# A change to a kernel

A Trainium2 kernel in raw Bass. Each change is traced through the code before it is run; then its result is given, and at the end why.

## The inputs

From the reference program:

~~~python
D_MODEL = 2048
BATCH = 1
SEQ = 256
DEPTH = 1
N_MIXERS = 3
EPS = 1e-6
SB_HEADS = 16
SB_HEAD_DIM = D_MODEL // SB_HEADS
SB_WIDTH = SB_HEADS * SB_HEAD_DIM
Q_BLOCK = 128
GM_CHUNK = 128
GM_GROUPS = 16
GM_WIDTH = D_MODEL
GM_GROUP_DIM = GM_WIDTH // GM_GROUPS
SSD_INNER = 2 * D_MODEL
SSD_HEAD_DIM = 64
SSD_HEADS = SSD_INNER // SSD_HEAD_DIM
SSD_GROUPS = 8
SSD_HPG = SSD_HEADS // SSD_GROUPS
SSD_STATE = 128
SSD_CONV = 4
SSD_CHUNK = 128
SSD_CONV_DIM = SSD_INNER + 2 * SSD_GROUPS * SSD_STATE
SSD_PROJ = SSD_INNER + SSD_CONV_DIM + SSD_HEADS
MLP_HIDDEN = 4 * D_MODEL
N_A = len(range(0, DEPTH, N_MIXERS))
N_B = len(range(1, DEPTH, N_MIXERS))
N_C = len(range(2, DEPTH, N_MIXERS))
DEPTH_2 = 2
MIX = D_MODEL
D_MLA = MIX // 2
D_CONV = MIX - D_MLA
N_HEADS = 8
NOPE_DIM = 128
ROPE_DIM = 64
V_DIM = D_MLA // N_HEADS
QK_DIM = NOPE_DIM + ROPE_DIM
Q_LORA = 512
KV_LORA = 256
ROPE_THETA = 10000.0
CONV_K = 31
_drawn_inputs = setup_inputs
def setup_inputs(seed=0):
    out = dict(first_inputs(seed))
    for name, value in second_inputs(seed + 1).items():
        if name != "x":
            out[name + "_2"] = value
    return out
def setup_inputs(seed=0):
    import zlib
    import numpy as np
    out = dict(_drawn_inputs(seed))
    spreads = {}
    factors = {'norm_mix_g': 3.837,
     'norm_mlp_g': 3.291,
     'sb_q_norm_g': 8.0,
     'sb_k_norm_g': 8.0,
     'ada_b_2': 4.893,
     'norm_g_2': 3.779,
     'q_lat_g_2': 8.0,
     'kv_lat_g_2': 8.0,
     'q_norm_g_2': 8.0,
     'k_norm_g_2': 8.0,
     'glu_b_2': 8.0,
     'dw_b_2': 8.0,
     'conv_ln_g_2': 5.456,
     'conv_ln_b_2': 8.0,
     'b_pw_2': 8.0}
    for name, (base, spread) in spreads.items():
        noise = np.random.default_rng([zlib.crc32(name.encode()), seed]).standard_normal(out[name].shape)
        drawn = base * np.exp(spread * noise) if base else spread * noise
        out[name] = __import__('jax').numpy.asarray(drawn.astype(out[name].dtype))
    for name, factor in factors.items():
        out[name] = (out[name] * factor).astype(out[name].dtype)
    return out
~~~

## The kernel

This version passes the check below. Parts that the changes do not touch are left out, as marked.

~~~python
import numpy as np
import concourse.bass as bass
from concourse import mybir
from collections import defaultdict
from contextlib import ExitStack
F32 = mybir.dt.float32
F32R = mybir.dt.float32r
I32 = mybir.dt.int32
ALU = mybir.AluOpType
ACT = mybir.ActivationFunctionType
AXX = mybir.AxisListType.X
K = 1024
EPS = 1e-6
D = 2048
NR, NH, LA = 5, 4, 3
# ... lines 16 to 18 left out
    def up(self, *name):
        self.n += self.step
        self.value[name] = self.n
        return self.sem, self.step
    def at(self, *name):
        return self.sem, self.value.get(name, 1)
class Banks:
# ... lines 26 to 32 left out
    def ap(self, name):
        return self.P[:, self.first + self.use.get(name, 0) % 4, :]
    def filled(self, name):
        return self.sem_ready[self.use.get(name, 0) % 4], 1
    def ready(self, name):
        n = self.use.get(name, 0)
        return self.sem_ready[n % 4], n // 4 + 1
    def drained(self, name):
        return self.sem_emptied[self.use.get(name, 0) % 4], 1
    def emptied(self, name):
        n = self.use.get(name, 0)
        return self.sem_emptied[n % 4], n // 4 + 1
class Nothing:
    def wait_ge(self, *a, **k):
        return self
    then_inc = dma_start = matmul = transpose = activation = tensor_copy = tensor_tensor = wait_ge
    tensor_scalar = scalar_tensor_tensor = tensor_reduce = reciprocal = memset = preload_act_table_set = wait_ge
class Unit:
# ... lines 51 to 56 stand in the diff
        sem = lambda n: ctx.enter_context(nc.semaphore(n))
        at = [16512]
        def put(name, shape, dt=F32, off=None):
            size = int(np.prod(shape[1:])) * 4
            if off is None:
                off = at[0]
                at[0] += (size + 31) // 32 * 32
            return nc.alloc_sbuf_tensor_at(name, shape, dt, offset=off)
# ... lines 65 to 67 left out
        X = put("X", [128, 2, D])
        oA = at[0]
        AH = put("AH", [128, 16, 256], F32R)
        AL = put("AL", [128, 16, 256], F32R)
        oBH = at[0]
        BH = put("BH", [128, 16, 256], F32R)
        oBL = at[0]
# ... lines 75 to 81 stand in the diff
        MOD = put("MOD", [128, 2, 48])
        TRG = put("TRG", [128, 4, 64])
# ... lines 84 to 88 left out
        SCL = put("SCL", [128, 16])
        GQ = put("GQ", [128, 4])
        oS = at[0]
# ... lines 92 to 97 left out
        ONE = CST[:, 640:768]
# ... lines 99 to 110 left out
        RN = put("RN", [128, 2, 2, 512], off=oS + 16 * K)
        VR = put("VR", [128, 3, 128], off=oS + 24 * K)
        DR = put("DR", [31, 2, 1024], off=oS + 26 * K)
# ... lines 114 to 121 stand in the diff
        KLH = put("KLH", [128, 2, 256], F32R, off=o2 + 16 * K)
        KLL = put("KLL", [128, 2, 256], F32R, off=o2 + 18 * K)
        KV = put("KV", [128, 2, 512], off=o2 + 20 * K)
        QN = put("QN", [128, 2, 384], off=o2 + 24 * K)
        QR = put("QR", [128, 4, 64], off=o2 + 27 * K)
# ... lines 127 to 131 left out
        RK = put("RK", [128, 2, 64], off=o2 + 43 * K + 512)
        ULH = put("ULH", [128, 8, 256], F32R, off=oA)
        ULL = put("ULL", [128, 8, 256], F32R, off=oA + 8 * K)
# ... lines 135 to 142 stand in the diff
        QLH = put("QLH", [128, 4, 256], F32R, off=oBL + 8 * K)
        QLL = put("QLL", [128, 4, 256], F32R, off=oBL + 12 * K)
        UTk = put("UTk", [128, 128], off=oBL + 6 * K)
# ... lines 146 to 154 left out
        for g, names in enumerate(rows):
            for name, n in names:
                r = nrow[g]
                src = A[name][:, 0:128] if name in ("q_norm_g_2", "k_norm_g_2") else A[name].rearrange("a (r p) -> (a r) p", p=128)
# ... lines 159 to 166 left out
        of = lambda name, n, l: col[name][:, n * l:n * l + n]
        units, done, after, pairs_used, side = [], {}, defaultdict(list), [0, 0], [0]
        opened = {}
        def unit(g, c, src, r0, k0, nk, c0, w, first, last, pair=None):
            if first:
                p = side[0] if pair is None else pair
                side[0] = 1 - p
                opened[g, c] = (p, pairs_used[p])
                pairs_used[p] += 1
            done[g, c] = len(units)
            units.append(Unit(g, c, src, r0, k0, nk, c0, w, first, last, opened[g, c][0], opened[g, c][1]))
# ... lines 178 to 220 left out
            m1_units(e)
            m2_units(e - 1)
# ... lines 223 to 229 stand in the diff
            b = len(units)
            L0.append(b)
# ... lines 232 to 239 left out
            def z_units(c):
                c0, w = zc[c]
                for k in range(0, 16, 2):
# ... lines 243 to 251 stand in the diff
                    for i in range(n):
                        after[d + 4 + n + i].append(("lat_turn", l, c, i))
            def up_units(g):
                for k in (0, 2):
                    unit(("q", l), g, A["w_q_up_2"][l], k * 128, k, 2, 384 * g, 384, k == 0, k == 2)
                after[done[("q", l), g]].append(("q_evict", l, g))
                unit(("k", l), g, A["w_kv_up_2"][l], 0, 0, 2, 512 * g, 512, True, True)
                d = done[("k", l), g]
                after[d].append(("k_evict", l, g))
                after[d + 4] += [("att_turn", l, g, 0), ("att_turn", l, g, 1)]
                after[d + 5] += [("att_turn", l, g, 2), ("att_turn", l, g, 3)]
                after[d + 6] += [("att_scores", l, g, 0), ("att_scores", l, g, 1)]
                after[d + 7].append(("att_recip", l, g))
# ... lines 265 to 321 stand in the diff
        for u in range(NU):
            step = -1 if u < 2 else 0 if u < 4 else u - 4
            items.append(("w", u))
            split[step].append(len(items) - 1)
            while adas and u >= 16 and 192 - len(adas) < 192 * (u - 15) / (first_end - 48):
                nxt = u + 1
                items.append(("a", adas.pop(0)))
                split[nxt - 4].append(len(items) - 1)
# ... lines 330 to 335 stand in the diff
        for i in range(3, 8):
            after[i - 3].append(("x_turn", "qkv", i))
# ... lines 338 to 343 left out
        raw = [sem(f"raw{i}") for i in range(NR)]
        ada_used, w_high, w_low, unit_done = sem("ada_used"), sem("w_high"), sem("w_low"), sem("unit_done")
        pair_emptied = [sem("pair_emptied0"), sem("pair_emptied1")]
        T = Banks(P, 4, [sem(f"bank_ready{i}") for i in range(4)], [sem(f"bank_emptied{i}") for i in range(4)])
        s_cst, s_gain, s_vec, s_bias, s_out = sem("consts_in"), sem("gain_in"), sem("vectors_in"), sem("bias_in"), sem("stored")
        s_x = [sem(f"x_in{c}") for c in range(4)]
        tally = lambda n: Tally(sem(n))
        cols, c_act, angle_d, angle_a = tally("columns"), tally("c_act"), tally("angle_vec"), tally("angle_sin")
        sq_sum, ms, rstd = tally("square_sums"), tally("mean_square"), tally("rstd")
# ... lines 353 to 356 left out
        pads, tabs, sig = tally("pads"), tally("tables"), tally("sigmoid")
        lat_sq, lat_ms, lat_r, lat_n, lat_high = tally("lat_squares"), tally("lat_mean"), tally("lat_rstd"), tally("lat_normed"), tally("lat_high")
        kr_sq, kr_sum, kr_rot = tally("krope_squares"), tally("krope_sum"), tally("krope_rotated")
# ... lines 360 to 373 stand in the diff
        def psum(g, c, t, w=512):
            return P[:, 2 * opened[g, c][0] + t, 0:w]
        flat = lambda ap: ap.rearrange("p a b -> p (a b)")
        tiles = lambda ap: ap.rearrange("p (a b) -> p a b", b=128)
        low_of = {"qkv": (AH, AL), "wo": (BH, BL), "m1": (AH, AL)}
        for e in range(8):
# ... lines 380 to 386 stand in the diff
            x_ready["m1", c] = emptied("wo", c)
        def tensor_program(e):
# ... lines 389 to 393 left out
            def turn(pb, src, i, kt, last=None):
                for t in range(2):
                    m = e.transpose(pb[:, (2 * i + t) * 128:(2 * i + t + 1) * 128], src[:, t, kt * 128:(kt + 1) * 128], IDN)
                return m
# ... lines 398 to 402 left out
            def columns(part):
# ... lines 404 to 446 left out
            def sb_out(j, hp):
# ... lines 448 to 457 left out
                m.then_inc(*T.filled(("av", j, hp)))
            def hid_turn(c, i):
# ... lines 460 to 462 left out
                turn(pb, RN[:, c % 2, :, :], 1, 2 * i + 1).then_inc(*T.filled(("hid", c, i)))
            def h_turn(l, n):
                pb = bank(("h", l, n))
                e.wait_ge(*n_act.at(l, n // 2))
                e.wait_ge(*n_dve.at(l, n // 2))
                turn(pb, N, 0, 2 * n)
# ... lines 469 to 479 stand in the diff
                src = NQ if c == 4 else NK
                turn(pb, src, 0, 2 * i)
                turn(pb, src, 1, 2 * i + 1).then_inc(*T.filled(("lat", l, c, i)))
            def att_turn(l, g, which):
                pb = bank(("tt", l, g, which))
                e.wait_ge(*q_rot.at(l, g))
                e.wait_ge(*k_nrm.at(l, g))
                n = 128 if which < 2 else 64
                for h in range(2):
                    for t in range(2):
                        src = (QN[:, t, h * 192:h * 192 + 128], KV[:, t, h * 256:h * 256 + 128], QR[:, 2 * t + h, :], KR2[:, 2 * t + h, :])[which]
                        m = e.transpose(pb[0:n, (2 * h + t) * 128:(2 * h + t + 1) * 128], src, IDN)
                m.then_inc(*T.filled(("tt", l, g, which)))
            def att_scores(l, g, h):
# ... lines 494 to 507 left out
            def att_out(l, g):
# ... lines 509 to 516 left out
                m.then_inc(*T.filled(("ao", l, g)))
            def att_back(l, g):
                pb = bank(("ab", l, g))
                e.wait_ge(*T.emptied(("ao", l, g)))
                src = FB[:, g % 2, :].rearrange("p (t n) -> p t n", t=2)
                turn(pb, src, 0, 0)
# ... lines 523 to 542 stand in the diff
                e.wait_ge(*ln_p.at(l))
                for t in range(2):
                    m = e.matmul(pb[:, t * 128:(t + 1) * 128], ST[:, 78 + t:79 + t].to_broadcast([128, 128]), IDN, start=True, stop=True)
                m.then_inc(*T.filled(("lnr", l)))
            def gate_rows(l, j):
# ... lines 548 to 555 left out
            def p_turn(l, c, i):
# ... lines 557 to 560 left out
            tasks = dict(x_turn=x_turn, columns=columns, ada_sum=ada_sum, qk_turn=qk_turn, sb_scores=sb_scores, sb_sums=sb_sums, sb_out=sb_out,
                         hid_turn=hid_turn, h_turn=h_turn, glu=glu, lat_turn=lat_turn, att_turn=att_turn, att_scores=att_scores,
                         att_flip=att_flip, att_out=att_out, att_back=att_back, ln_mean=ln_mean, ln_var=ln_var, ln_scale=ln_scale,
                         gate_rows=gate_rows, p_turn=p_turn)
            def await_rows(g, k):
# ... lines 566 to 573 left out
                elif g[0] in ("q", "k"):
# ... lines 575 to 581 stand in the diff
            e.wait_ge(s_gain, 16)
            e.wait_ge(s_cst, 16)
            pb = bank(("mix", 0))
            e.transpose(pb[:, 0:16], VR[0:16, 0, :], CST[0:16, 0:16]).then_inc(*T.filled(("mix", 0)))
# ... lines 586 to 614 left out
        def scalar_program(e):
# ... lines 616 to 623 left out
            def x_turn(g, i):
                gain = VC[:, 0:16] if g == "qkv" else col["norm_mlp_g"]
                e.wait_ge(*(T.emptied(("mix", 0)) if g == "qkv" else cols.at("rest")))
                if g == "m1":
                    e.wait_ge(unit_done, done["qkv", 11] + 1)
# ... lines 629 to 633 left out
            def x_square(g, c):
# ... lines 635 to 641 stand in the diff
                    square_sum(JX[:, t, :], X[:, t, c * 512:(c + 1) * 512], ST[:, 64 + 4 * t + c:65 + 4 * t + c], sq_sum, g, c, t)
            def columns(part):
                e.wait_ge(*cols.at("rest"))
                e.activation(CC[:, :], col["c_2"], ACT.Silu).then_inc(*c_act.up(0))
            def angles(part):
                e.wait_ge(*angle_d.at("sin" if part == 0 else "cos"))
# ... lines 648 to 718 left out
            def h_turn(l, n):
                name = ("h", l, n)
                if n % 2:
# ... lines 722 to 725 left out
                    for i in range(2):
                        kt = 2 * n + i
                        m = e.activation(FB[:, n % 4, i * 256:(i + 1) * 256], T.ap(name)[:, i * 256:(i + 1) * 256], ACT.Identity,
                                         scale=SCL[:, kt:kt + 1], bias=MOD[:, l, kt:kt + 1])
                    m.then_inc(*T.drained(name))
                e.wait_ge(*T.emptied(name))
                e.activation(flat(AH[:, 2 * n:2 * n + 2, :]), FB[:, n % 4, :], ACT.Copy).then_inc(*h_high.up(l, n))
            def z_evict(l, c):
                g = ("z", l)
# ... lines 735 to 743 stand in the diff
                    e.activation(NQ[:, 0, :], psum(g, c, 0), ACT.Copy)
                    e.activation(NQ[:, 1, :], psum(g, c, 1), ACT.Copy).then_inc(*drained)
# ... lines 746 to 748 left out
                elif c == 5:
# ... lines 750 to 752 left out
                    m.then_inc(*drained)
# ... lines 754 to 756 left out
                else:
                    dst, f = (SMG, ACT.Silu) if c < 8 else (SCG, ACT.Copy)
# ... lines 759 to 803 left out
            def att_scores(l, g, h):
                isc, m = 192.0 ** -0.5, ST[:, 44 + 2 * h:46 + 2 * h]
                e.wait_ge(*mx.at(l, g, h))
                e.activation(SCO[:, h, 0:128], SCO[:, h, 0:128], ACT.Exp, scale=isc, bias=m[:, 0:1], accum_out=ST[:, 48 + 2 * h:49 + 2 * h])
                e.activation(SCO[:, h, 128:384], SCO[:, h, 128:384], ACT.Exp, scale=isc, bias=m[:, 1:2],
                             accum_out=ST[:, 49 + 2 * h:50 + 2 * h]).then_inc(*ex.up(l, g, h))
            def att_flip(l, g, h):
# ... lines 811 to 813 left out
                e.activation(PTB[:, h, :], T.ap(("pt", l, g, h))[:, 0:384], ACT.Copy).then_inc(*T.drained(("pt", l, g, h)))
# ... lines 815 to 858 stand in the diff
                e.activation(g, g, ACT.Silu).then_inc(*gact.up(l))
            def gate_rows(l, j):
                e.wait_ge(*T.ready(("gate", l, j)))
                e.activation(G[:, j * 512:(j + 1) * 512], T.ap(("gate", l, j)), ACT.Copy).then_inc(*T.drained(("gate", l, j)))
            def p_turn(l, c, i):
                kt = 8 + 4 * c + 2 * i
                e.wait_ge(*T.ready(("pt2", l, c, i)))
                e.activation(flat(BH[:, kt:kt + 2, :]), T.ap(("pt2", l, c, i)), ACT.Copy).then_inc(*p_high.up(l, c, i))
# ... lines 867 to 880 stand in the diff
            e.dma_start(VR[0:16, 0, :], A["norm_mix_g"].rearrange("a (r p) -> (a r) p", p=128)).then_inc(s_gain, 16)
            e.dma_start(CST[:, :], A["consts"]).then_inc(s_cst, 16)
# ... lines 883 to 888 left out
        def vector_program(e):
            def fma(o, x, s, y, op0, op1):
                return e.scalar_tensor_tensor(out=o, in0=x, scalar=s, in1=y, op0=op0, op1=op1)
            def low(o, x, h):
                return e.tensor_tensor(o, x, h.bitcast(F32), ALU.subtract)
# ... lines 894 to 911 left out
                e.tensor_reduce(ST[:, 72:74], ST[:, 64:72].rearrange("p (a b) -> p a b", b=4), AXX, ALU.add).then_inc(*ms.up(g, "sum"))
# ... lines 913 to 919 left out
                e.tensor_copy(VC[:, 178:274], pb[:, 256:352]).then_inc(*T.drained(("columns", 0)))
# ... lines 921 to 924 left out
                e.tensor_copy(DW[:, :, :, :].rearrange("p a b c -> p (a b c)"), T.ap(("columns", 1))[:, 0:496]).then_inc(*T.drained(("columns", 1)))
# ... lines 926 to 931 left out
                chain(e.tensor_scalar(kk, kk, 12582912.0, None, ALU.add), "up")
# ... lines 933 to 967 left out
                    e.tensor_tensor(TA[:, h, :], T.ap(("sum", j, h))[:, 0:384], TA[:, h, :], ALU.add).then_inc(*T.drained(("sum", j, h)))
# ... lines 969 to 1059 left out
            def att_recip(l, g):
# ... lines 1061 to 1063 left out
            def att_out(l, g):
                pb, f = T.ap(("ao", l, g)), FB[:, g % 2, :]
                e.wait_ge(*T.ready(("ao", l, g)))
                e.wait_ge(*rcp.at(l, g))
# ... lines 1068 to 1070 left out
                for t in range(2):
                    for h in range(2):
                        s = slice((2 * t + h) * 128, (2 * t + h + 1) * 128)
                        m = fma(f[:, s], pb[:, s], ST[:, 52 + 2 * h + t:53 + 2 * h + t], SMG[:, t, (2 * g + h) * 128:(2 * g + h + 1) * 128], ALU.mult, ALU.mult)
                m.then_inc(*T.drained(("ao", l, g)))
# ... lines 1076 to 1112 stand in the diff
                if c:
                    e.wait_ge(*T.ready(("pt2", l, 0, 1)))
                for t in range(2):
                    m = e.tensor_tensor(MP[:, t, :], psum(("p", l), c, t), SCG[:, t, c * 512:(c + 1) * 512], ALU.mult)
                m.then_inc(pair_emptied[opened[("p", l), c][0]], 1)
            def p_turn(l, c, i):
# ... lines 1119 to 1142 stand in the diff
                    r = RAW[:, i % NR, :]
                    if kind == "w":
                        size = units[n].nk * units[n].w
                        e.wait_ge(w_high, n + 1)
                        low(WL[:, n % NH, 0:size], r[:, 0:size], WH[:, n % NH, 0:size]).then_inc(w_low, 1)
# ... lines 1148 to 1154 stand in the diff
                            if q >= 0:
                                e.wait_ge(*T.ready(("ada", q // 6, q % 6)))
                            e.tensor_scalar(acc, r, CC[:, 0:1], None, ALU.mult).then_inc(ada_used, 1)
                        else:
                            e.wait_ge(ada_used, ada_of(l, pc, kt))
                            fma(acc, r, CC[:, kt:kt + 1], acc, ALU.mult, ALU.add).then_inc(ada_used, 1)
            e.wait_ge(*T.ready(("mix", 0)))
            e.tensor_copy(VC[:, 0:16], T.ap(("mix", 0))[:, 0:16]).then_inc(*T.drained(("mix", 0)))
# ... lines 1163 to 1167 left out
        def pool_program(e):
# ... lines 1169 to 1234 left out
                e.tensor_tensor(x, x, spread(ST[:, 28:32], 4, 192), ALU.mult).then_inc(*q_rot.up(l, g, "normed"))
# ... lines 1236 to 1239 left out
            def k_evict(l, g):
                kn = KV[:, :, :].rearrange("p t (h d) -> p (t h) d", h=2)[:, :, 0:128]
                e.wait_ge(*k_ms.at(l, g))
                power(ST[:, 40:44], ST[:, 36:40], 4).then_inc(*k_nrm.up(l, g, "rstd"))
                e.wait_ge(*k_nrm.at(l, g, "rstd"))
                e.tensor_tensor(kn, kn, spread(ST[:, 40:44], 4, 128), ALU.mult)
                e.wait_ge(*kr_rot.at(l))
                if g:
                    e.wait_ge(*T.ready(("tt", l, g - 1, 3)))
# ... lines 1249 to 1279 stand in the diff
                    if name in tasks:
                        tasks[name](*a)
        def sync_program(e):
            x_in = A["x"][0].rearrange("(t p) d -> p t d", p=128)
            def load(i):
# ... lines 1285 to 1290 left out
                        e.wait_ge(ada_used, ada_of(*m) + 1)
                if kind == "w":
# ... lines 1293 to 1298 stand in the diff
                e.dma_start(dst, src).then_inc(raw[i % NR], 16)
            for c in range(4):
                e.dma_start(X[:, :, c * 512:(c + 1) * 512], x_in[:, :, c * 512:(c + 1) * 512]).then_inc(s_x[c], 16)
                load(c)
            load(4)
            for dst, src, k in vload:
                e.dma_start(dst, src, **k).then_inc(s_vec, 16)
            for i in range(5, len(items)):
# ... lines 1307 to 1313 stand in the diff
            program(Nothing())
        for t in tallies:
            t.n = 0
        T.n = 0
# ... lines 1318 to 1364 left out
~~~

## The check

Each version is built for the chip and then run in the instruction-level simulator with its race detector on. The run must end, and the outputs must be finite and agree with the reference within bounds. A version can fail by a data race, a semaphore race, a deadlock, NaN or inf, wrong values, a read of memory that it has not written, or a refusal by the build. The simulator fills memory that was never written with NaN and refuses most reads of bytes that still belong to an earlier tile.

## Change 1, to the kernel above

~~~diff
--- before.py
+++ after.py
@@ -51,6 +51,7 @@
     def __init__(self, g, c, src, r0, k0, nk, c0, w, first, last, pair, n):
         self.g, self.c, self.src, self.r0, self.k0, self.nk, self.c0, self.w = g, c, src, r0, k0, nk, c0, w
         self.first, self.last, self.pair, self.n = first, last, pair, n
+        self.halves = g[0] == "z" and c < 4
 def build(nc, A, out):
     ctx = ExitStack()
     with ctx:
@@ -75,7 +76,7 @@
         BL = put("BL", [128, 16, 256], F32R)
         FB = put("FB", [128, 4, 512])
         oPB = at[0]
-        PB = put("PB", [128, 4, 256])
+        U0 = put("U0", [128, 2, 512])
         CST = put("CST", [128, 6 * 128 + 32 + 1])
         VC = put("VC", [128, 276])
         DW = put("DW", [128, 2, 8, 31])
@@ -114,8 +115,7 @@
         PI = put("PI", [128, 2], I32, off=oS + 34 * K)
         AG = put("AG", [128, 8, 64], off=oS + 35 * K)
         UT = put("UT", [128, 8, 286], off=oS)
-        LNS = put("LNS", [128, 4, 256], off=oS)
-        SQL = put("SQL", [128, 2, 512], off=oS + 4 * K)
+        SQL = put("SQL", [128, 4, 512], off=oS)
         o2 = oS + 9152
         SMG = put("SMG", [128, 2, 1024], off=o2)
         SCG = put("SCG", [128, 2, 1024], off=o2 + 8 * K)
@@ -135,8 +135,7 @@
         G = put("G", [128, D], off=oA + 16 * K)
         MP = put("MP", [128, 2, 512], off=oA + 24 * K)
         BR = put("BR", [1, 1024], off=oA + 28 * K)
-        UV = put("UV", [128, 2, 512], off=oBH)
-        UG = put("UG", [128, 2, 512], off=oBH + 4 * K)
+        U1 = put("U1", [128, 2, 512], off=oBH + 4 * K)
         CA = put("CA", [128, 8, 256], off=oBH + 8 * K)
         NQ = put("NQ", [128, 2, 512], off=oBL)
         NK = put("NK", [128, 2, 256], off=oBL + 4 * K)
@@ -223,7 +222,7 @@
         m2_units(7)
         first_end = len(units)
         after[first_end - 1].append(("rms", ("m2", 7)))
-        zc = [(1856, 512), (2880, 512), (2368, 512), (3392, 512), (0, 512), (512, 320), (832, 512), (1344, 512), (3904, 512), (4416, 512)]
+        zc = [(1856, 512), (2112, 512), (2368, 512), (2624, 512), (0, 512), (512, 320), (832, 512), (1344, 512), (3904, 512), (4416, 512)]
         L0, zend = [], []
         for l in range(2):
             w_in, w_o = A["w_in_2"][l], A["w_out_2"][l]
@@ -243,9 +242,8 @@
                     unit(("z", l), c, w_in, k * 128, k, 2, c0, w, k == 0, k == 14)
                 d = done[("z", l), c]
                 after[d].append(("z_evict", l, c))
-                if c in (1, 3):
-                    for i in range(4):
-                        after[d + 1 + i // 2].append(("glu", l, 2 * (c - 1) + i))
+                if c < 4:
+                    after[d + 1] += [("glu", l, 2 * c), ("glu", l, 2 * c + 1)]
                 if c in (4, 5):
                     n = 2 - (c - 4)
                     after[d + 2 + n].append(("lat_scale", l, c))
@@ -265,57 +263,57 @@
                 after[d + 8] += [("att_flip", l, g, 0), ("att_flip", l, g, 1)]
                 after[d + 9].append(("att_out", l, g))
                 after[d + 10].append(("att_back", l, g))
-            def p_units(c, pair):
+            def p_units(c):
                 for k in range(0, 8, 2):
-                    unit(("p", l), c, A["w_pw_2"][l], k * 128, k, 2, 512 * c, 512, k == 0, k == 6, pair)
+                    unit(("p", l), c, A["w_pw_2"][l], k * 128, k, 2, 512 * c, 512, k == 0, k == 6)
                 d = done[("p", l), c]
                 after[d].append(("p_evict", l, c))
                 after[d + 1].append(("p_turn", l, c, 0))
                 after[d + 2].append(("p_turn", l, c, 1))
-            def o_units(c, ks, pair):
-                for k in ks:
-                    unit(("o", l), c, w_o, k * 128, k, 2, 512 * c, 512, k == 0, k == 14, pair)
-            for c in range(7):
+            def o_units(part, c):
+                for k in range(8 * part, 8 * part + 8, 2):
+                    unit((("oa", "ob")[part], l), c, w_o, k * 128, k, 2, 512 * c, 512, k % 8 == 0, k % 8 == 6)
+                d = done[(("oa", "ob")[part], l), c]
+                after[d].append(("o_add", l, part, c))
+                if part and l == 0:
+                    after[d].append(("x_square", ("o", 0), c))
+            for c in (0, 1, 4, 5, 2):
                 z_units(c)
-            for g in range(3):
-                up_units(g)
-                z_units(7 + g)
+            up_units(0)
+            z_units(6)
+            z_units(3)
+            up_units(1)
+            z_units(7)
+            up_units(2)
+            z_units(8)
+            up_units(3)
+            z_units(9)
             zend.append(len(units))
-            up_units(3)
-            p0 = side[0]
-            p1 = 1 - p0
-            o_units(0, (0, 2), p0)
-            p_units(0, p1)
-            o_units(0, (4,), p0)
-            p_units(1, p1)
-            o_units(0, (6, 8, 10), p0)
-            o_units(1, (0, 2), p1)
-            o_units(0, (12, 14), p0)
-            o_units(1, range(4, 16, 2), p1)
-            o_units(2, range(0, 16, 2), p0)
-            o_units(3, range(0, 16, 2), p1)
             for c in range(4):
-                d = done[("o", l), c]
-                after[d].append(("o_add", l, c))
-                if l == 0:
-                    after[d].append(("x_square", ("o", 0), c))
+                o_units(0, c)
+            for c in range(2):
+                p_units(c)
+            for c in range(4):
+                o_units(1, c)
             if l == 0:
-                after[done[("o", 0), 3]].append(("rms", ("o", 0)))
-            for half in range(2):
-                s = b + 19 + 24 * half
-                for k in range(31):
-                    after[s + k - k // 4].append(("conv", l, half, k))
-            s = b + 67
-            after[s].append(("ln_mean", l))
+                after[done[("ob", 0), 3]].append(("rms", ("o", 0)))
+            for i in range(248):
+                after[b + 9 + i * 89 // 248].append(("conv", l, i))
+            after[b + 60].append(("ln_sum", l, 0))
+            s = b + 98
+            after[s].append(("ln_sum", l, 1))
+            after[s + 1].append(("ln_mean", l))
+            after[s + 2].append(("ln_centre", l))
             after[s + 4].append(("ln_var", l))
-            after[s + 5].append(("ln_scale", l))
+            after[s + 5].append(("ln_rstd", l))
+            after[s + 6].append(("ln_scale", l))
+            for cp in range(4):
+                after[s + 6 + cp].append(("ln_act", l, cp))
             s = zend[l] - 1
             after[s].append(("pw_bias", l))
-            for cp in range(4):
-                after[s + cp].append(("ln_act", l, cp))
-            after[s + 4].append(("gate_act", l))
             for j in range(4):
-                after[s + 4 + j].append(("gate_rows", l, j))
+                after[s + j].append(("gate_rows", l, j))
+            after[s + 9].append(("gate_act", l))
         NU = len(units)
         adas = [(l, pc, kt) for l in range(2) for pc in range(6) for kt in range(16)]
         items, step_of, split = [], {}, defaultdict(list)
@@ -330,6 +328,10 @@
                 if items[-1][1][2] == 15:
                     after[nxt - 1].append(("ada_sum", items[-1][1][0], items[-1][1][1]))
         assert not adas
+        landed, transfers = [], [0] * NR
+        for i, (kind, n) in enumerate(items):
+            transfers[i % NR] += 2 if kind == "w" and units[n].halves else 1
+            landed.append(16 * transfers[i % NR])
         ada_of = lambda l, pc, kt: 96 * l + 16 * pc + kt
         for i in range(3):
             after[-1].append(("x_turn", "qkv", i))
@@ -360,14 +362,13 @@
         q_sq, q_ms, q_rot, rot = tally("q_squares"), tally("q_mean"), tally("q_rotated"), tally("rotating")
         k_sq, k_ms, k_nrm = tally("k_squares"), tally("k_mean"), tally("k_normed")
         mx, ex, rcp, o_high = tally("score_max"), tally("score_exp"), tally("score_recip"), tally("o_high")
-        prod, conv_p, conv_d = tally("conv_product"), tally("conv_pool"), tally("conv_dve")
-        ln_d, ln_a, ln_p, ln_seen, ul_high, ul_low, gact = tally("ln_dve"), tally("ln_square"), tally("ln_rstd"), tally("ln_seen"), tally("ul_high"), tally("ul_low"), tally("gate_silu")
-        p_high, x_done_p, x_done_d = tally("p_high"), tally("x_added_pool"), tally("x_added_dve")
+        conv_d, x_mid = tally("conv"), tally("x_half_added")
+        ln_d, ln_a, ln_p, ul_high, ul_low, gact = tally("ln_dve"), tally("ln_square"), tally("ln_rstd"), tally("ul_high"), tally("ul_low"), tally("gate_silu")
+        p_high, x_done = tally("p_high"), tally("x_added")
         tallies = [cols, c_act, angle_d, angle_a, sq_sum, ms, rstd, x_high, h_high, h_low, n_act, n_dve, scl, qk_sq, qk_ms, qk_done, qk_red,
                    lnexp, tn_mask, a_exp, a_mask, bh_high, hid_sq, hid_high, hid_low, pads, tabs, sig, lat_sq, lat_ms, lat_r, lat_n, lat_high,
-                   kr_sq, kr_sum, kr_rot, q_sq, q_ms, q_rot, rot, k_sq, k_ms, k_nrm, mx, ex, rcp, o_high, prod, conv_p, conv_d,
-                   ln_d, ln_a, ln_p, ln_seen, ul_high, ul_low, gact, p_high, x_done_p, x_done_d]
-        POOL_CT = (3, 6, 7)
+                   kr_sq, kr_sum, kr_rot, q_sq, q_ms, q_rot, rot, k_sq, k_ms, k_nrm, mx, ex, rcp, o_high, conv_d, x_mid,
+                   ln_d, ln_a, ln_p, ul_high, ul_low, gact, p_high, x_done]
         def emptied(g, c):
             p, n = opened[g, c]
             return pair_emptied[p], n + 1
@@ -380,7 +381,7 @@
             low_of["m2", e] = (BH[:, 8 * (e % 2):8 * (e % 2) + 8, :], BL[:, 8 * (e % 2):8 * (e % 2) + 8, :])
         for l in range(2):
             low_of["z", l], low_of["q", l], low_of["k", l] = (AH, AL), (QLH, QLL), (KLH, KLL)
-            low_of["p", l], low_of["o", l] = (ULH, ULL), (BH, BL)
+            low_of["p", l], low_of["oa", l], low_of["ob", l] = (ULH, ULL), (BH, BL), (BH, BL)
         x_ready = {}
         for c in range(4):
             x_ready["qkv", c] = (s_x[c], 16)
@@ -469,11 +470,10 @@
                 turn(pb, N, 1, 2 * n + 1).then_inc(*T.filled(("h", l, n)))
             def glu(l, ct):
                 pb = bank(("glu", l, ct))
-                j, i = ct // 4, ct % 4
-                e.wait_ge(*emptied(("z", l), 2 * j))
-                e.wait_ge(*emptied(("z", l), 2 * j + 1))
-                turn(pb, UV, 0, i)
-                turn(pb, UG, 1, i).then_inc(*T.filled(("glu", l, ct)))
+                U = (U0, U1)[ct // 2 % 2]
+                e.wait_ge(*emptied(("z", l), ct // 2))
+                turn(pb, U, 0, ct % 2)
+                turn(pb, U, 1, 2 + ct % 2).then_inc(*T.filled(("glu", l, ct)))
             def lat_turn(l, c, i):
                 pb = bank(("lat", l, c, i))
                 e.wait_ge(*lat_n.at(l, c))
@@ -523,20 +523,17 @@
                 turn(pb, src, 1, 1).then_inc(*T.filled(("ab", l, g)))
             def ln_mean(l):
                 pb = bank(("lnm", l))
-                for ct in range(8):
-                    e.wait_ge(*(conv_p if ct in POOL_CT else conv_d).at(l, ct, 30))
-                    m = e.matmul(pb[:, 0:256], ONE, CA[:, ct, :], start=ct == 0, stop=ct == 7)
+                for part in range(2):
+                    e.wait_ge(*ln_d.at(l, "sum", part))
+                    m = e.matmul(pb[:, 0:256], ONE, FB[:, 2, part * 256:(part + 1) * 256], start=part == 0, stop=part == 1)
                 m.then_inc(*T.filled(("lnm", l)))
             def ln_var(l):
                 pb = bank(("lnv", l))
-                for cp in range(4):
-                    e.wait_ge(*ln_a.at(l, cp))
-                    for i in range(2):
-                        for t in range(2):
-                            m = e.matmul(pb[:, t:t + 1], SQL[:, cp % 2, i * 256 + t * 128:i * 256 + (t + 1) * 128], ONE[:, 0:1],
-                                         start=cp == 0 and i == 0 and t == 0, stop=cp == 3 and i == 1 and t == 1, skip_group_check=True)
-                    if cp < 3:
-                        m.then_inc(*ln_seen.up(l, cp))
+                for part in range(2):
+                    e.wait_ge(*ln_d.at(l, "squares", part))
+                    for t in range(2):
+                        m = e.matmul(pb[:, t:t + 1], FB[:, 3, part * 256 + t * 128:part * 256 + (t + 1) * 128], ONE[:, 0:1],
+                                     start=part == 0 and t == 0, stop=part == 1 and t == 1, skip_group_check=True)
                 m.then_inc(*T.filled(("lnv", l)))
             def ln_scale(l):
                 pb = bank(("lnr", l))
@@ -575,7 +572,7 @@
                     e.wait_ge(*T.emptied(("lat", g[1], 4 if g[0] == "q" else 5, k // 2)))
                 elif g[0] == "p":
                     e.wait_ge(*ul_low.at(g[1], k // 2))
-                elif k < 8:
+                elif g[0] == "oa":
                     e.wait_ge(*T.emptied(("ab", g[1], k // 2)))
                 else:
                     e.wait_ge(*T.emptied(("pt2", g[1], (k - 8) // 4, k // 2 % 2)))
@@ -635,7 +632,7 @@
                 if g == "in":
                     e.wait_ge(s_x[c], 16)
                 elif g[0] == "o":
-                    e.wait_ge(*(x_done_d if c == 3 else x_done_p).at(0, c, 1))
+                    e.wait_ge(*x_done.at(0, c, 1))
                 else:
                     e.wait_ge(*emptied(g, c))
                 for t in range(2):
@@ -735,9 +732,9 @@
                 wait_chunk(g, c)
                 drained = (pair_emptied[opened[g, c][0]], 1)
                 if c < 4:
-                    dst = UG if c % 2 else UV
+                    dst = (U0, U1)[c % 2]
                     if c > 1:
-                        e.wait_ge(*T.ready(("glu", l, 3)))
+                        e.wait_ge(*T.ready(("glu", l, 2 * c - 3)))
                     e.activation(dst[:, 0, :], psum(g, c, 0), ACT.Copy)
                     e.activation(dst[:, 1, :], psum(g, c, 1), ACT.Copy).then_inc(*drained)
                 elif c == 4:
@@ -815,44 +812,23 @@
             def att_back(l, g):
                 e.wait_ge(*T.ready(("ab", l, g)))
                 e.activation(flat(BH[:, 2 * g:2 * g + 2, :]), T.ap(("ab", l, g)), ACT.Copy).then_inc(*o_high.up(l, g))
-            def conv(l, half, k):
-                for ct in POOL_CT:
-                    if ct // 4 != half:
-                        continue
-                    x, w = UT[:, ct, k:k + 256], DW[:, l, ct, k:k + 1]
-                    if k == 0:
-                        e.wait_ge(*T.emptied(("glu", l, ct)))
-                        e.wait_ge(*T.emptied(("columns", 1)))
-                        e.activation(CA[:, ct, :], x, ACT.Identity, scale=w, bias=of("dw_b_2", 8, l)[:, ct:ct + 1]).then_inc(*prod.up(l, ct, k))
-                    else:
-                        if len(ring) > 3:
-                            e.wait_ge(*conv_p.at(*ring[-4]))
-                        e.activation(PB[:, len(ring) % 4, :], x, ACT.Copy, scale=w).then_inc(*prod.up(l, ct, k))
-                        ring.append((l, ct, k))
-            ring = []
-            def ln_var(l):
-                e.wait_ge(*ln_d.at(l, "centred"))
+            def ln_centre(l):
                 for cp in range(4):
-                    if cp > 1:
-                        e.wait_ge(*ln_seen.at(l, cp - 2))
-                    e.activation(SQL[:, cp % 2, :], flat(CA[:, 2 * cp:2 * cp + 2, :]), ACT.Square).then_inc(*ln_a.up(l, cp))
+                    e.wait_ge(*(ln_d.at(l, "centred") if cp < 2 else T.emptied(("lnm", l))))
+                    e.activation(SQL[:, cp, :], flat(CA[:, 2 * cp:2 * cp + 2, :]), ACT.Square).then_inc(*ln_a.up(l, cp))
             def pw_bias(l):
                 e.wait_ge(unit_done, zend[l])
                 e.dma_start(BR[0:1, :], A["b_pw_2"][l:l + 1, :]).then_inc(s_bias, 16)
             def ln_act(l, cp):
                 lg, lb = of("conv_ln_g_2", 8, l), of("conv_ln_b_2", 8, l)
-                e.wait_ge(*ln_d.at(l, "normed"))
-                if cp > 1:
-                    e.wait_ge(*ul_low.at(l, cp - 2))
-                else:
-                    e.wait_ge(*T.ready(("lnv", l)))
+                e.wait_ge(*(ln_d.at(l, "normed") if cp < 2 else T.emptied(("lnr", l))))
                 for i in range(2):
                     ct = 2 * cp + i
-                    m = e.activation(SQL[:, cp % 2, i * 256:(i + 1) * 256], CA[:, ct, :], ACT.Silu, scale=lg[:, ct:ct + 1], bias=lb[:, ct:ct + 1])
+                    m = e.activation(SQL[:, cp, i * 256:(i + 1) * 256], CA[:, ct, :], ACT.Silu, scale=lg[:, ct:ct + 1], bias=lb[:, ct:ct + 1])
                 m.then_inc(*ul_high.up(l, cp, "silu"))
                 e.wait_ge(unit_done, zend[l])
                 e.wait_ge(*ul_high.at(l, cp, "silu"))
-                e.activation(flat(ULH[:, 2 * cp:2 * cp + 2, :]), SQL[:, cp % 2, :], ACT.Copy).then_inc(*ul_high.up(l, cp))
+                e.activation(flat(ULH[:, 2 * cp:2 * cp + 2, :]), SQL[:, cp, :], ACT.Copy).then_inc(*ul_high.up(l, cp))
             def gate_act(l):
                 e.wait_ge(*emptied(("z", l), 9))
                 g = SCG[:, :, :].rearrange("p t n -> p (t n)")
@@ -867,14 +843,14 @@
             tasks = dict(x_turn=x_turn, x_square=x_square, columns=columns, angles=angles, qk_evict=qk_evict, v_evict=v_evict, qk_turn=qk_turn,
                          sb_scores=sb_scores, sb_sums=sb_sums, sb_out=sb_out, hid_evict=hid_evict, hid_turn=hid_turn, x_norm=x_norm, h_turn=h_turn,
                          z_evict=z_evict, glu=glu, lat_turn=lat_turn, q_evict=q_evict, k_evict=k_evict, att_turn=att_turn, att_scores=att_scores,
-                         att_flip=att_flip, att_back=att_back, conv=conv, ln_var=ln_var, pw_bias=pw_bias, ln_act=ln_act, gate_act=gate_act,
+                         att_flip=att_flip, att_back=att_back, ln_centre=ln_centre, pw_bias=pw_bias, ln_act=ln_act, gate_act=gate_act,
                          gate_rows=gate_rows, p_turn=p_turn)
             def highs(step):
                 for i in split[step]:
                     kind, n = items[i]
                     if kind == "w":
                         size = units[n].nk * units[n].w
-                        e.wait_ge(raw[i % NR], 16 * (i // NR + 1))
+                        e.wait_ge(raw[i % NR], landed[i])
                         if n >= NH:
                             e.wait_ge(unit_done, n - NH + 1)
                         e.activation(WH[:, n % NH, 0:size], RAW[:, i % NR, 0:size], ACT.Copy).then_inc(w_high, 1)
@@ -1076,37 +1052,44 @@
             def att_back(l, g):
                 e.wait_ge(*o_high.at(l, g))
                 low(flat(BL[:, 2 * g:2 * g + 2, :]), T.ap(("ab", l, g)), flat(BH[:, 2 * g:2 * g + 2, :])).then_inc(*T.drained(("ab", l, g)))
-            def conv(l, half, k):
-                for ct in range(4 * half, 4 * half + 4):
-                    if ct in POOL_CT:
-                        continue
-                    x, w = UT[:, ct, k:k + 256], DW[:, l, ct, k:k + 1]
-                    if k == 0:
-                        e.wait_ge(*T.emptied(("glu", l, ct)))
-                        e.wait_ge(*T.emptied(("columns", 1)))
-                        e.tensor_scalar(CA[:, ct, :], x, w, of("dw_b_2", 8, l)[:, ct:ct + 1], ALU.mult, ALU.add).then_inc(*conv_d.up(l, ct, 0))
-                    else:
-                        e.wait_ge(*conv_d.at(l, ct, k - 1))
-                        fma(CA[:, ct, :], x, w, CA[:, ct, :], ALU.mult, ALU.add).then_inc(*conv_d.up(l, ct, k))
-            def ln_mean(l):
+            def conv(l, i):
+                ct, k = 2 * (i // 62) + i % 2, i % 62 // 2
+                x, w = UT[:, ct, k:k + 256], DW[:, l, ct, k:k + 1]
+                if k == 0:
+                    e.wait_ge(*T.emptied(("glu", l, ct)))
+                    e.wait_ge(*T.emptied(("columns", 1)))
+                    e.tensor_scalar(CA[:, ct, :], x, w, of("dw_b_2", 8, l)[:, ct:ct + 1], ALU.mult, ALU.add).then_inc(*conv_d.up(l, ct, 0))
+                else:
+                    e.wait_ge(*conv_d.at(l, ct, k - 1))
+                    fma(CA[:, ct, :], x, w, CA[:, ct, :], ALU.mult, ALU.add).then_inc(*conv_d.up(l, ct, k))
+            def over_tiles(o, x):
+                return e.tensor_reduce(o, x.rearrange("p c n -> p n c"), AXX, ALU.add)
+            def ln_sum(l, part):
+                for ct in range(4 * part, 4 * part + 4):
+                    e.wait_ge(*conv_d.at(l, ct, 30))
+                over_tiles(FB[:, 2, part * 256:(part + 1) * 256], CA[:, 4 * part:4 * part + 4, :]).then_inc(*ln_d.up(l, "sum", part))
+            def ln_centre(l):
                 e.wait_ge(*T.ready(("lnm", l)))
-                e.tensor_scalar(LNS[:, 0, :], T.ap(("lnm", l))[:, 0:256], 1.0 / 1024, None, ALU.mult).then_inc(*T.drained(("lnm", l)))
-                e.wait_ge(*T.emptied(("lnm", l)))
+                mean = T.ap(("lnm", l))[:, 0:256].rearrange("p (a n) -> p a n", a=1).to_broadcast([128, 4, 256])
                 for i in range(2):
                     ca = CA[:, 4 * i:4 * i + 4, :]
-                    m = e.tensor_tensor(ca, ca, LNS[:, 0:1, :].to_broadcast([128, 4, 256]), ALU.subtract)
-                m.then_inc(*ln_d.up(l, "centred"))
-            def ln_var(l):
+                    fma(ca, mean, -1.0 / 1024, ca, ALU.mult, ALU.add).then_inc(*(T.drained(("lnm", l)) if i else ln_d.up(l, "centred")))
+                for i in range(2):
+                    e.wait_ge(*ln_a.at(l, 2 * i + 1))
+                    sq = SQL[:, 2 * i:2 * i + 2, :].rearrange("p a (c n) -> p (a c) n", c=2)
+                    over_tiles(FB[:, 3, i * 256:(i + 1) * 256], sq).then_inc(*ln_d.up(l, "squares", i))
+            def ln_rstd(l):
                 e.wait_ge(*T.ready(("lnv", l)))
                 e.tensor_scalar(ST[:, 76:78], T.ap(("lnv", l))[:, 0:2], 1.0 / 1024, EPS, ALU.mult, ALU.add).then_inc(*T.drained(("lnv", l)))
             def ln_scale(l):
                 e.wait_ge(*T.ready(("lnr", l)))
-                e.tensor_copy(LNS[:, 2, :], T.ap(("lnr", l))[:, 0:256]).then_inc(*T.drained(("lnr", l)))
-                e.wait_ge(*T.emptied(("lnr", l)))
-                e.tensor_tensor(CA[:, :, :], CA[:, :, :], LNS[:, 2:3, :].to_broadcast([128, 8, 256]), ALU.mult).then_inc(*ln_d.up(l, "normed"))
+                rstd = T.ap(("lnr", l))[:, 0:256].rearrange("p (a n) -> p a n", a=1).to_broadcast([128, 4, 256])
+                for i in range(2):
+                    ca = CA[:, 4 * i:4 * i + 4, :]
+                    e.tensor_tensor(ca, ca, rstd, ALU.mult).then_inc(*(T.drained(("lnr", l)) if i else ln_d.up(l, "normed")))
             def ln_act(l, cp):
                 e.wait_ge(*ul_high.at(l, cp))
-                low(flat(ULL[:, 2 * cp:2 * cp + 2, :]), SQL[:, cp % 2, :], flat(ULH[:, 2 * cp:2 * cp + 2, :])).then_inc(*ul_low.up(l, cp))
+                low(flat(ULL[:, 2 * cp:2 * cp + 2, :]), SQL[:, cp, :], flat(ULH[:, 2 * cp:2 * cp + 2, :])).then_inc(*ul_low.up(l, cp))
             def p_evict(l, c):
                 e.wait_ge(unit_done, done[("p", l), c] + 1)
                 e.wait_ge(*gact.at(l))
@@ -1119,24 +1102,26 @@
                 kt = 8 + 4 * c + 2 * i
                 e.wait_ge(*p_high.at(l, c, i))
                 low(flat(BL[:, kt:kt + 2, :]), T.ap(("pt2", l, c, i)), flat(BH[:, kt:kt + 2, :])).then_inc(*T.drained(("pt2", l, c, i)))
-            def o_add(l, c):
-                e.wait_ge(unit_done, done[("o", l), c] + 1)
+            def o_add(l, part, c):
+                g = (("oa", "ob")[part], l)
+                e.wait_ge(unit_done, done[g, c] + 1)
                 e.wait_ge(*T.emptied(("gate", l, c)))
+                if part:
+                    e.wait_ge(*(x_mid.at(l, 3, 1) if c == 0 else x_done.at(l, c - 1, 1)))
+                elif c:
+                    e.wait_ge(*x_mid.at(l, c - 1, 1))
                 for t in range(2):
-                    if c > 1:
-                        e.wait_ge(*x_done_p.at(l, c - 2, t))
-                    m = e.tensor_tensor(FB[:, (2 * c + t) % 4, :], psum(("o", l), c, t), G[:, c * 512:(c + 1) * 512], ALU.mult)
-                m.then_inc(pair_emptied[opened[("o", l), c][0]], 1)
-                if c == 3:
-                    e.wait_ge(*emptied(("o", l), 3))
-                    for t in range(2):
-                        o = X[:, t, c * 512:(c + 1) * 512]
-                        e.tensor_tensor(o, o, FB[:, (2 * c + t) % 4, :], ALU.add).then_inc(*x_done_d.up(l, c, t))
+                    m = e.tensor_tensor(FB[:, t, :], psum(g, c, t), G[:, c * 512:(c + 1) * 512], ALU.mult)
+                m.then_inc(pair_emptied[opened[g, c][0]], 1)
+                e.wait_ge(*emptied(g, c))
+                for t in range(2):
+                    o = X[:, t, c * 512:(c + 1) * 512]
+                    e.tensor_tensor(o, o, FB[:, t, :], ALU.add).then_inc(*(x_done if part else x_mid).up(l, c, t))
             tasks = dict(x_turn=x_turn, x_add=x_add, rms=rms, columns=columns, ada_sum=ada_sum, qk_norm=qk_norm, sb_scores=sb_scores, sb_sums=sb_sums,
                          sb_out=sb_out, hid_turn=hid_turn, mod_scale=mod_scale, x_norm=x_norm, h_turn=h_turn, h_low=h_low_, rope_tables=rope_tables,
                          glu=glu, z_evict=z_evict, lat_scale=lat_scale, lat_turn=lat_turn, q_evict=q_evict, k_evict=k_evict, att_turn=att_turn,
-                         att_scores=att_scores, att_recip=att_recip, att_out=att_out, att_back=att_back, conv=conv, ln_mean=ln_mean, ln_var=ln_var,
-                         ln_scale=ln_scale, ln_act=ln_act, p_evict=p_evict, p_turn=p_turn, o_add=o_add)
+                         att_scores=att_scores, att_recip=att_recip, att_out=att_out, att_back=att_back, conv=conv, ln_sum=ln_sum, ln_centre=ln_centre,
+                         ln_rstd=ln_rstd, ln_scale=ln_scale, ln_act=ln_act, p_evict=p_evict, p_turn=p_turn, o_add=o_add)
             def lows(step):
                 for i in split[step]:
                     kind, n = items[i]
@@ -1148,7 +1133,7 @@
                     else:
                         l, pc, kt = n
                         acc = ACC2[:, (6 * l + pc) % 2, :]
-                        e.wait_ge(raw[i % NR], 16 * (i // NR + 1))
+                        e.wait_ge(raw[i % NR], landed[i])
                         if kt == 0:
                             e.wait_ge(*c_act.at(0))
                             q = 6 * l + pc - 2
@@ -1249,31 +1234,11 @@
                 e.tensor_tensor(KR2[:, :, :].rearrange("p (t h) d -> p t h d", t=2),
                                 RK[:, :, :].rearrange("p t (h d) -> p t h d", h=1).to_broadcast([128, 2, 2, 64]),
                                 ST[:, 40:44].rearrange("p (t h d) -> p t h d", t=2, d=1).to_broadcast([128, 2, 2, 64]), ALU.mult).then_inc(*k_nrm.up(l, g))
-            def conv(l, half, k):
-                if k == 0:
-                    return
-                for ct in POOL_CT:
-                    if ct // 4 == half:
-                        if k == 1:
-                            e.wait_ge(*prod.at(l, ct, 0))
-                        else:
-                            e.wait_ge(*conv_p.at(l, ct, k - 1))
-                        e.wait_ge(*prod.at(l, ct, k))
-                        e.tensor_tensor(CA[:, ct, :], CA[:, ct, :], PB[:, ring[0] % 4, :], ALU.add).then_inc(*conv_p.up(l, ct, k))
-                        ring[0] += 1
-            ring = [0]
-            def ln_var(l):
+            def ln_rstd(l):
                 e.wait_ge(*T.emptied(("lnv", l)))
                 power(ST[:, 78:80], ST[:, 76:78], 2).then_inc(*ln_p.up(l))
-            def o_add(l, c):
-                if c == 3:
-                    return
-                e.wait_ge(*emptied(("o", l), c))
-                for t in range(2):
-                    o = X[:, t, c * 512:(c + 1) * 512]
-                    e.tensor_tensor(o, o, FB[:, (2 * c + t) % 4, :], ALU.add).then_inc(*x_done_p.up(l, c, t))
             tasks = dict(rms=rms, qk_evict=qk_evict, qk_norm=qk_norm, sb_scores=sb_scores, sb_sums=sb_sums, rope_tables=rope_tables, z_evict=z_evict,
-                         q_evict=q_evict, k_evict=k_evict, conv=conv, ln_var=ln_var, o_add=o_add)
+                         q_evict=q_evict, k_evict=k_evict, ln_rstd=ln_rstd)
             e.wait_ge(s_cst, 16)
             for step in range(-1, NU):
                 for name, *a in after[step]:
@@ -1293,6 +1258,13 @@
                     u = units[n]
                     dst = RAW[:, i % NR, 0:u.nk * u.w].rearrange("p (k n) -> p k n", k=u.nk)
                     src = u.src[u.r0:u.r0 + 128 * u.nk, u.c0:u.c0 + u.w].rearrange("(k p) n -> p k n", p=128)
+                    if u.halves:
+                        dst = dst.rearrange("p k (s n) -> p k s n", s=2)
+                        for k in range(2):
+                            r = u.r0 + 128 * k
+                            src = u.src[r:r + 128, u.c0:u.c0 + 1280].rearrange("p (s n) -> p s n", n=256)[:, 0:5:4, :]
+                            e.dma_start(dst[:, k, :, :], src).then_inc(raw[i % NR], 16)
+                        return
                 else:
                     l, pc, kt = n
                     dst, src = RAW[:, i % NR, :], A["ada_w_2"][l, kt * 128:(kt + 1) * 128, pc * 1024:(pc + 1) * 1024]
@@ -1307,7 +1279,7 @@
                 load(i)
             for c in range(4):
                 for t in range(2):
-                    e.wait_ge(*(x_done_d if c == 3 else x_done_p).at(1, c, t))
+                    e.wait_ge(*x_done.at(1, c, t))
                     e.dma_start(out[0, t * 128:(t + 1) * 128, c * 512:(c + 1) * 512], X[:, t, c * 512:(c + 1) * 512]).then_inc(s_out, 16)
             e.wait_ge(s_out, 128)
         for program in (tensor_program, scalar_program, vector_program, pool_program):
~~~

### Trace

1. Hunks in order.
- `Unit.halves`: true for z chunks 0 to 3.
- `PB` becomes `U0` [128,2,512], both 4096 bytes. `LNS` goes and `SQL` becomes [128,4,512] at `oS`. `UV`/`UG` become `U1` at `oBH + 4 * K`.
- `zc` chunks 0 to 3 now hold 256 value and 256 gate columns; `glu` moves to `d + 1`.
- Group `o` splits into `oa` and `ob`. z and up units are reordered, conv becomes 248 steps, and the LN tasks are rescheduled.
- `landed` replaces `16 * (i // NR + 1)`. Tallies `prod`, `conv_p`, `ln_seen`, `x_done_p`, `x_done_d` go; `x_mid`, `x_done` come.
- The engine programs follow: Pool loses conv and o_add; VectorE gains `ln_sum`, `ln_centre`, `ln_rstd`; sync issues two DMAs per halved unit.

2. Halved loads. Chunk 3 has c0 = 2624, so `c0:c0 + 1280` ends at 3904. Split into five runs of 256, `0:5:4` takes runs 0 and 4: columns 2624..2879 and 3648..3903. Chunk 0 gives 1856 and 2880, the two old starts. The destination `p k (s n)` fills 2 x 256 of row block k, and z units have nk = 2, so `range(2)` covers them.

3. Can `raw` be met early? Each DMA adds 16, and both readers wait for `landed[i]`, the slot's cumulative sum including both transfers. With one plain and then one halved item the sum is 16 + 32 = 48, which nothing smaller can reach. The Trainium skill warns that partial counts prove nothing when DMAs share a semaphore; here only the full total is waited for. The slot-reuse waits in `load` are unchanged.

4. Unit positions relative to b: z0 0-7, z1 8-15, z4 16-23, z5 24-31, z2 32-39, up0 40-42, z6 43-50, z3 51-58, up1 59-61, z7 62-69, up2 70-72, z8 73-80, up3 81-83, z9 84-91, oa 92-107, p 108-115, ob 116-131. Lat turns fall at 29, 30 and 36, before 40. `att_out` g=0 falls at 51, after z6 (50); g=2 at 81, after z7 (69). The moved order feeds its readers.

5. U0 and U1. Chunk 0 writes U0, read by glu 0 and 1. Chunk 2 rewrites it after `T.ready(("glu", l, 2 * c - 3))` = glu 1. Chunk 3 rewrites U1 after glu 3. The first read waits for `emptied(("z", l), ct // 2)`. `turn(pb, U, 1, 2 + ct % 2)` takes the gate half, so tile ct = 2c + i is still correct.

6. Does U1 meet `BH`? It covers bytes 4K to 8K, BH tiles 4..7, which `att_back` g = 2 and 3 write at 82 and 93. glu 7 reads U1 at 59, and `att_back` waits for a later PE transpose; matmuls complete in program order per the skill. The g = 0 write at 52 hits 0 to 2K, vacated by UV. Other aliases of `oPB` are in left-out lines; the size is unchanged.

7. Conv. i=0 is at 9, after glu 0 at 8. i=62 (ct 2) is at 31, after 16. i=124 (ct 4) is at 53, after 40. i=186 (ct 6) is at 75, after 59. i=247 is at 97. Each ct takes k = 0..30, and `conv_d.at(l, ct, k - 1)` orders the in-place sum. `ln_sum(0)` at 60 waits for ct 0..3, whose last step is 9 + 123*89//248 = 53; `ln_sum(1)` at 98 follows 97.

8. Is `FB[:, 2]` safe from 60 to 99? `att_out` and `att_back` use `g % 2`, slots 0 and 1. `o_add` now uses `FB[:, t]`, 0 and 1, where the old form used all four. h_turn wrote FB before z0 could finish. No other printed access hits slot 2 in that span; the glu bodies are left out.

9. SQL over UT: 8192 bytes inside UT's 9152. The first SQL write waits for `ln_d.at(l, "centred")`, which follows both `ln_sum`s and hence every conv read. The silu overwrite waits for "normed", later on VectorE than both square reductions. All four cp slices are separate, so dropping the `ul_low` wait is covered.

10. LN order. VectorE subtracts the mean for ct 0..3 ("centred"), then 4..7 (lnm drained). ScalarE squares cp 0,1 after the first, 2,3 after the second. VectorE reduces after `ln_a` 1 and 3; `ln_a` 3 also implies the second subtract landed, so `ln_scale` reads finished CA. PE `ln_var` waits for "squares", Pool for lnv emptied, PE `ln_scale` for `ln_p`. No cycle: each wait points at an earlier step, or at another engine's earlier work in the same step.

11. Legality. The `fma` has one PSUM input (`mean`) and one SBUF, within the one-PSUM-tensor rule. `over_tiles` reduces [128,256,4] along the free dimension to [128,256]. `(a c)` merges with strides 512 and 256. In `ln_var`, only part 0, t 0 starts; column 1 then overwrites on a cleared bit and adds in part 1. The skill's has_written account supports that.

12. G at `oA + 16 * K` overlies AL, which z9 reads until unit 91. `gate_rows` moves to 91. Its G write waits for `T.ready(("gate", l, j))`, from a PE task filed after unit 91, so z9's matmuls are complete. The PE loop itself is left out. ULH and BR wait for `unit_done` >= zend explicitly.

13. oa/ob accumulation. oa k=6 at unit 95 needs ab 3, task 93. ob k=14 at 119 needs pt2 (1,1), task 117. Each group has its own start and stop and one `pair_emptied` increment. Between adds, FB reuse waits for `x_mid(c - 1, 1)` or `x_done(c - 1, 1)`; part 1 c = 0 waits for `x_mid(l, 3, 1)`, so X holds the first half. Does anything starve? p unit 108 needs ul_low 0, task 104; unit 111 needs ul_low 3, task 107. Both are earlier.

14. `x_square` and the stores use `x_done`, raised only in part 1, so partial sums are not exported. `p_evict` at 111 follows `gate_act` at 100. No printed line reads a removed tally.

15. Forecast: no printed line gives a failure. The riskiest new access is the long life of `FB[:, 2]` beside attention's use of FB, closed by `FB[:, g % 2, :]` and `FB[:, t, :]`. What remains is the unseen glu, pad and gate bodies. A pass is expected.

Verdict before the run: it passes the check (chance of passing: 77 in 100).

### Result

The version passed the check. It also gave the right result on a Trainium2 chip.

## Why change 1 passed

A near version deadlocked:

~~~text
DeadlockException: Deadlock detected!
simulate(): machine quiescent with 10 timeline(s) still parked — deadlock:
  Core 0: PE waits for ACT, ACT waits for PE.
  Core 0: PE is stuck at I-17510 (EventSemaphore, just before kernel.py:397): bank_emptied2 (Sem117) is 45 and must be >= 46. ACT I-4496 (Activation, kernel.py:725) would add 1, but comes 60 instructions after I-4403, where ACT is stuck; 17 more instructions would add to it.
  Core 0: ACT is stuck at I-4403 (Activation, kernel.py:842): bank_ready2 (Sem113) is 46 and must be >= 47. PE I-17514 (Matmult, kernel.py:397) would add 1, but comes 4 instructions after I-17510, where PE is stuck; 18 more instructions would add to it.
[cut]
~~~

From that version to this one:

~~~diff
--- before.py
+++ after.py
@@ -815,5 +815,5 @@
             def ln_centre(l):
                 for cp in range(4):
-                    e.wait_ge(*ln_d.at(l, "centred", cp // 2))
+                    e.wait_ge(*(ln_d.at(l, "centred") if cp < 2 else T.emptied(("lnm", l))))
                     e.activation(SQL[:, cp, :], flat(CA[:, 2 * cp:2 * cp + 2, :]), ACT.Square).then_inc(*ln_a.up(l, cp))
             def pw_bias(l):
@@ -822,5 +822,5 @@
             def ln_act(l, cp):
                 lg, lb = of("conv_ln_g_2", 8, l), of("conv_ln_b_2", 8, l)
-                e.wait_ge(*ln_d.at(l, "normed", cp // 2))
+                e.wait_ge(*(ln_d.at(l, "normed") if cp < 2 else T.emptied(("lnr", l))))
                 for i in range(2):
                     ct = 2 * cp + i
@@ -1074,5 +1074,5 @@
                 for i in range(2):
                     ca = CA[:, 4 * i:4 * i + 4, :]
-                    m = fma(ca, mean, -1.0 / 1024, ca, ALU.mult, ALU.add).then_inc(*ln_d.up(l, "centred", i))
+                    fma(ca, mean, -1.0 / 1024, ca, ALU.mult, ALU.add).then_inc(*(T.drained(("lnm", l)) if i else ln_d.up(l, "centred")))
                 for i in range(2):
                     e.wait_ge(*ln_a.at(l, 2 * i + 1))
@@ -1087,5 +1087,5 @@
                 for i in range(2):
                     ca = CA[:, 4 * i:4 * i + 4, :]
-                    e.tensor_tensor(ca, ca, rstd, ALU.mult).then_inc(*ln_d.up(l, "normed", i))
+                    e.tensor_tensor(ca, ca, rstd, ALU.mult).then_inc(*(T.drained(("lnr", l)) if i else ln_d.up(l, "normed")))
             def ln_act(l, cp):
                 e.wait_ge(*ul_high.at(l, cp))
~~~

The easiest place to break is the count of PSUM bank drains in the rewritten layer norm. From the code, `ready` and `emptied` return `n // 4 + 1` for a use numbered `n`, so every filled bank must get exactly one drain.

`ln_mean` and `ln_scale` on TensorE fill `("lnm", l)` and `("lnr", l)`. VectorE now reads both straight from PSUM, in two halves. The second half signals `T.drained(("lnm", l)) if i else ln_d.up(l, "centred")`, and `lnr` does the same with "normed". So one increment both frees the bank and tells ScalarE that tiles 4 to 7 are done; hence the waits on `T.emptied(("lnm", l))` and `T.emptied(("lnr", l))`.

The near version raised only `ln_d` on both halves, so neither bank was ever drained. Its message shows PE stuck because `bank_emptied2` "is 45 and must be >= 46", one short, while ACT waits for `bank_ready2` to reach 47 from a later PE instruction. The ACT drain that would supply the missing count comes 60 instructions after the one where ACT is stuck. By line position ACT is likely at `p_turn`. Whether `lnm` or `lnr` is the missing drain on that bank depends on left-out lines of `Banks`. The difference between the versions is exactly these drains and the waits that go with them.

The trace in hindsight. The forecast was right. Step 10 decided it: it followed the layer norm through both halves and noted "lnm drained", and it found each wait pointing backward. Its weakness is coverage: it never counted one drain per filled bank, did not mention that `lnr` is drained, and step 15 named `FB[:, 2]` as the riskiest access instead. The near run shows that the drain count was the riskier spot. Steps 6, 8, 12 and 15 leaned on left-out lines; the pass under the race detector found no fault there in the simulated run, and the chip gave the right result.

To carry over. When a PSUM read is split or its copy to SBUF is removed, check that every bank fill still has exactly one drain increment, placed on the last instruction that reads that bank.
